# A change to a kernel

A Trainium2 kernel in Tile. Each change is traced through the code before it is run; then its result is given, and at the end why.

## The inputs

From the reference program:

~~~python
D_MODEL = 2048
BATCH = 1
SEQ = 256
DEPTH = 2
N_MIXERS = 2
HEAD_DIM = 128
EPS = 1e-6
FOX_HEADS = D_MODEL // HEAD_DIM
FOX_BLOCK = 128
DIL_PATTERNS = ((128, 1), (512, 4), (2048, 16))
N_GROUPS = len(DIL_PATTERNS)
DIL_SPAN = 128
DIL_HEADS = D_MODEL // (2 * HEAD_DIM)
DIL_V_DIM = D_MODEL // DIL_HEADS
ALIBI_MAX_EXP = 8.0
D_FF = 4 * D_MODEL
N_FOX_LAYERS = (DEPTH + 1) // 2
N_DIL_LAYERS = DEPTH // 2
kernel_name = "fox_dilated_hybrid_trunk"
_drawn_inputs = setup_inputs
def setup_inputs(seed: int = 0) -> dict:
    key = jax.random.key(seed)
    ks = jax.random.split(key, 16)
    D = D_MODEL
    nrm = lambda k, shape, fan_in: jax.random.normal(k, shape, jnp.float32) * fan_in ** -0.5
    x = jax.random.normal(ks[0], (BATCH, SEQ, D), jnp.float32)
    fox_qkv = nrm(ks[1], (N_FOX_LAYERS, D, 3 * FOX_HEADS * HEAD_DIM), D)
    fox_fg = 0.1 * nrm(ks[2], (N_FOX_LAYERS, D, FOX_HEADS), D)
    fox_w_in = jnp.concatenate([fox_qkv, fox_fg], axis=-1)
    fox_b_f = 3.0 + 0.1 * jax.random.normal(ks[3], (N_FOX_LAYERS, FOX_HEADS), jnp.float32)
    fox_q_gain = 1.0 + 0.02 * jax.random.normal(ks[4], (N_FOX_LAYERS, HEAD_DIM), jnp.float32)
    fox_k_gain = 1.0 + 0.02 * jax.random.normal(ks[5], (N_FOX_LAYERS, HEAD_DIM), jnp.float32)
    fox_w_out = nrm(ks[6], (N_FOX_LAYERS, FOX_HEADS * HEAD_DIM, D), FOX_HEADS * HEAD_DIM)
    dil_cols = 2 * N_GROUPS * DIL_HEADS * HEAD_DIM + DIL_HEADS * DIL_V_DIM
    dil_w_in = nrm(ks[7], (N_DIL_LAYERS, D, dil_cols), D)
    dil_q_gain = 1.0 + 0.02 * jax.random.normal(ks[8], (N_DIL_LAYERS, N_GROUPS, HEAD_DIM), jnp.float32)
    dil_k_gain = 1.0 + 0.02 * jax.random.normal(ks[9], (N_DIL_LAYERS, N_GROUPS, HEAD_DIM), jnp.float32)
    dil_w_out = nrm(ks[10], (N_DIL_LAYERS, DIL_HEADS * DIL_V_DIM, D), DIL_HEADS * DIL_V_DIM)
    mix_norm_g = 1.0 + 0.02 * jax.random.normal(ks[11], (DEPTH, D), jnp.float32)
    mlp_norm_g = 1.0 + 0.02 * jax.random.normal(ks[12], (DEPTH, D), jnp.float32)
    mlp_w_up = nrm(ks[13], (DEPTH, D, D_FF), D)
    mlp_w_down = nrm(ks[14], (DEPTH, D_FF, D), D_FF)
    return {"x": x, "fox_w_in": fox_w_in, "fox_b_f": fox_b_f, "fox_q_gain": fox_q_gain,
            "fox_k_gain": fox_k_gain, "fox_w_out": fox_w_out, "dil_w_in": dil_w_in,
            "dil_q_gain": dil_q_gain, "dil_k_gain": dil_k_gain, "dil_w_out": dil_w_out,
            "mix_norm_g": mix_norm_g, "mlp_norm_g": mlp_norm_g,
            "mlp_w_up": mlp_w_up, "mlp_w_down": mlp_w_down}
def setup_inputs(seed=0):
    import zlib
    import numpy as np
    out = dict(_drawn_inputs(seed))
    spreads = {}
    factors = {'fox_b_f': 23.272,
     'fox_q_gain': 8.0,
     'fox_k_gain': 8.0,
     'dil_q_gain': 8.0,
     'dil_k_gain': 8.0,
     'mix_norm_g': 4.687}
    for name, (base, spread) in spreads.items():
        noise = np.random.default_rng([zlib.crc32(name.encode()), seed]).standard_normal(out[name].shape)
        drawn = base * np.exp(spread * noise) if base else spread * noise
        out[name] = __import__('jax').numpy.asarray(drawn.astype(out[name].dtype))
    for name, factor in factors.items():
        out[name] = (out[name] * factor).astype(out[name].dtype)
    return out
~~~

## The kernel

This version passes the check below. Parts that the changes do not touch are left out, as marked.

~~~python
import math
from contextlib import ExitStack
import concourse.bass as bass
import concourse.tile as tile
from concourse import mybir
from concourse.masks import make_identity
from concourse._compat import with_exitstack
F32 = mybir.dt.float32
F32R = mybir.dt.float32r
I32 = mybir.dt.int32
AF = mybir.ActivationFunctionType
ALU = mybir.AluOpType
AX = mybir.AxisListType
PSUM = bass.MemoryType.PSUM
P = 128
D = 2048
S = 256
NT = S // P
NC = 512
NX = D // NC
KC = D // P
DFF = 4 * D
FH = 16
DH = 8
EPS = 1e-6
BIG = 1e30
SCALE = 128.0 ** -0.5
DILATION = (1, 4, 16)
SPAN = 128
N_SLOPES = 3 * DH
RAW_BUFS = 5
W_BUFS = 5
W_SUB = 2
RAW_SUB = 2
# ... lines 35 to 48 stand in the diff
        self.live = []
        self.done = set()
        self.running = False
        self.each_step = None
    def spawn(self, gen):
        self.live.append([self.now, None, gen])
        if not self.running:
            self._run()
    def _run(self):
        self.running = True
        for job in list(self.live):
            while job[0] <= self.now and (job[1] is None or job[1] in self.done):
                try:
                    got = next(job[2])
                except StopIteration:
                    self.live.remove(job)
                    break
                if isinstance(got, int):
                    job[0], job[1] = self.now + got, None
# ... lines 68 to 72 left out
    def tick(self):
        self.now += 1
        self._run()
        self.each_step()
    def need(self, key):
        tries = 0
        while key not in self.done:
            self.tick()
            tries += 1
            assert tries < 10000, key
@with_exitstack
def trunk(ctx: ExitStack, tc, x, fox_w_in, fox_b_f, fox_q_gain, fox_k_gain, fox_w_out, dil_w_in,
          dil_q_gain, dil_k_gain, dil_w_out, mix_norm_g, mlp_norm_g, mlp_w_up, mlp_w_down, out):
# ... lines 86 to 93 stand in the diff
        while at and traced[at - 1] is not pinned["last"]:
            at -= 1
        for i in traced[at:]:
            before = pinned.get(i.engine)
            if before is not None:
                tc.add_manual_dep(
                    i, before.name,
                    mybir.DependencyInfo(mybir.DependencyClass.NoSync, mybir.DependencyReason.DATA),
                    reason="in the order of the trace")
            pinned[i.engine] = i
        pinned["last"] = traced[-1]
    const = ctx.enter_context(tc.tile_pool(name="const", bufs=1))
    act = ctx.enter_context(tc.tile_pool(name="act", bufs=1))
    wpool = ctx.enter_context(tc.tile_pool(name="wpool", bufs=1))
# ... lines 108 to 114 stand in the diff
    pinned["last"] = nc.gpsimd.memset(warm, 0.0).ins
    jobs.each_step = pin
    ident = const.tile([P, P], F32, name="ident")
# ... lines 118 to 124 stand in the diff
        for _ in range(times):
            nc.tensor.matmul(spare, zeros[:, 0:P], zeros, start=True, stop=True)
    wake(7)
    gain = const.tile([P, 4 * KC + 8], F32, name="gain")
    MLP_G, FOX_G, DIL_G = 2 * KC + 8, 2 * KC, 2 * KC + 2
    def gain_rows(name, sources):
        rows = work.tile([2 * KC + 8, P], F32, tag="s", name=name, bufs=S_BUFS)
        at = 0
        for src in sources:
            nc.sync.dma_start(rows[at:at + src.shape[0], :], src)
            at += src.shape[0]
        return rows[0:at, :]
    def gain_columns(name, rows, at):
        n = rows.shape[0]
        ps = ps_tp.tile([P, 512], F32, tag="tp", name=f"ps_{name}")
        nc.tensor.transpose(ps[:, :n], rows, ident[:n, :n])
        nc.vector.tensor_copy(gain[:, at:at + n], ps[:, :n])
# ... lines 142 to 145 left out
    wfs = work.tile([P, KC, 2 * FH], F32R, tag="t1", name="wfs")
    tables = {}
    def distances():
        di = work.tile([P, 3 * P], I32, tag="s", name="di", bufs=S_BUFS)
# ... lines 150 to 152 left out
    def more_constants():
        yield 5
        wf = work.tile([P, KC, FH], F32, tag="t2", name="wf")
        nc.sync.dma_start(wf, fox_w_in[0][:, 3 * D:3 * D + FH].rearrange("(c p) n -> p c n", p=P))
        nc.sync.dma_start(bf, fox_b_f.to_broadcast([P, FH]))
        rows = gain_rows("g_rest", [fox_q_gain, fox_k_gain, dil_q_gain[0], dil_k_gain[0],
# ... lines 159 to 161 left out
        nc.scalar.copy(wfs[:, :, 0:FH], wf)
        nc.vector.tensor_sub(wfs[:, :, FH:2 * FH], wf, wfs[:, :, 0:FH].bitcast(F32))
        jobs.done.add("wf")
        yield 1
        gain_columns("g_rest", rows, FOX_G)
# ... lines 167 to 169 left out
        mask = work.tile([P, 3 * P], F32, tag="t0", name="mask")
# ... lines 171 to 174 left out
        jobs.done.add("mask")
    def dilation_tables():
        yield ("n1", "halves")
        di = distances()
        yield 4
        df = work.tile([P, 3 * P], F32, tag="s", name="df", bufs=S_BUFS)
        nc.vector.tensor_copy(df, di)
        for g, r in enumerate(DILATION):
            t = work.tile([P, 3 * P], F32, tag=f"t{g}", name=f"dist{g}")
            ok = work.tile([P, 3 * P], F32, tag="s", name=f"ok{g}", bufs=S_BUFS)
# ... lines 185 to 188 left out
            if r > 1:
                ri = work.tile([P, 3 * P], I32, tag="s", name=f"ri{g}", bufs=S_BUFS)
                nc.vector.tensor_scalar(ri, di, r - 1, None, ALU.bitwise_and)
                nc.vector.tensor_copy(t, ri)
                nc.vector.tensor_scalar(t, t, 0.0, None, ALU.is_equal)
                nc.vector.tensor_mul(ok, ok, t)
                yield 4
            nc.vector.tensor_mul(t, df, ok)
            nc.vector.tensor_scalar(ok, ok, -BIG, BIG, ALU.mult, ALU.add)
            nc.vector.tensor_add(t, t, ok)
            tables[g] = t
            jobs.done.add(("table", g))
            yield 4
# ... lines 202 to 215 stand in the diff
                add(w, (a * P, b * P), cols)
    def add_out(w):
        add_group(*((w, [(n * NC, NC)]) for n in range(3)), parts=OUT_PARTS)
        for n in range(3, NX):
            add(w, (0, D), [(n * NC, NC)])
    for j in range(4):
# ... lines 222 to 243 stand in the diff
    add_mlp(0)
    for q4 in range(4):
        heads = [[(c, 2 * P), (3 * DH * P + c, 2 * P)] for c in (g * DH * P + q4 * 2 * P for g in range(3))]
        value = [(6 * DH * P + q4 * NC, NC)]
        if q4 == 0:
            add_group((dil_w_in[0], value), (dil_w_in[0], heads[0]))
        for cols in heads[1:] if q4 == 0 else heads + [value]:
            add(dil_w_in[0], (0, D), cols)
    add_out(dil_w_out[0])
    add_mlp(1)
    issued = {}
    def move(dst, src):
        nc.sync.dma_start(dst, src)
# ... lines 257 to 277 stand in the diff
        i = state["split"]
        if i >= len(units):
            return
        hi = wpool.tile([P, W_SUB, NC], F32R, tag="wh", name=f"wh{i}", bufs=W_BUFS)
        lo = wpool.tile([P, W_SUB, NC], F32R, tag="wl", name=f"wl{i}", bufs=W_BUFS)
        splits.append((hi, lo))
        state["split"] += 1
        for part in parts:
            split_part(i, part)
# ... lines 287 to 330 stand in the diff
    def by_column(acc, apart=NC // 2):
        return acc.rearrange("p (b n h) -> p b h n", n=apart, h=2)
# ... lines 333 to 341 stand in the diff
            hi, lo = (in_turn(w[:, i, :]) for w in splits[used[0]])
            ah, al = lhs(k)
            for t in range(NT):
                tok = slice(t * P, (t + 1) * P)
                first, last = k == 0, k == KC - 1
# ... lines 347 to 365 stand in the diff
            for n, post in enumerate(posts):
                if a == 0:
                    banks.append(new(n))
                steps(banks[n], range(a, b))
                if b == KC:
                    jobs.spawn(post(banks[n]))
    def last_product(keys, lhs, ready):
        parts = [(0, slice(0, NC)), (1, slice(0, S)), (1, slice(S, NC))]
        acc = sums() + [ps_tp.tile([P, NC], F32, tag="tp", name="last")]
        begin = used[0]
        steps = [(k, x) for k in range(KC // 2) for x in range(len(parts))]
        steps += [(k, x) for x in range(len(parts)) for k in range(KC // 2, KC)]
        for k, x in steps:
            jobs.need(keys(k))
            t, cols = parts[x]
            hi, lo = (in_turn(w[:, k % W_SUB, :])[:, 0, cols.start // 2:cols.stop // 2, :]
                      for w in splits[begin + k // W_SUB])
            ah, al = lhs(k)
            tok = slice(t * P, (t + 1) * P)
            first, last = k == 0, k == KC - 1
            to = acc[x][:, 0:cols.stop - cols.start]
            nc.tensor.matmul(to, ah[:, tok], hi, start=first, stop=False)
            nc.tensor.matmul(to, ah[:, tok], lo, start=False, stop=False)
            nc.tensor.matmul(to, al[:, tok], hi, start=False, stop=last)
            if last:
                ready(to, t, cols)
            if k < KC // 2 and x == len(parts) - 1:
                if k % W_SUB == W_SUB - 1:
                    split()
                jobs.tick()
    hT = {}
    rstd = {}
    def norm_begin(tag):
        rstd[tag] = small.tile([P, NT], F32, tag="rstd", name=f"rstd_{tag}", bufs=2)
        hT[tag] = [None] * (KC // 2)
        return small.tile([P, NT, NX], F32, tag="ssp", name=f"ssp_{tag}", bufs=2)
    def transposed_by_dma(tag, col, n):
        tiles = []
        for t in range(NT):
            if tag != "n2" and n == 2:
                if t == 0:
                    both = work.tile([P, 3, 3 * P], F32, tag="sd", name=f"turned_{tag}_{n}", bufs=1)
                tile_ = both.rearrange("p a b -> p (a b)")[:, t * NC:(t + 1) * NC]
            else:
                tile_ = work.tile([P, NC], F32, tag="w", name=f"turned_{tag}_{n}_{t}", bufs=6)
            blocks = dram.tile([4, 32, 4, P], F32, tag="blocks", name=f"blocks_{tag}_{n}_{t}", bufs=4)
            nc.vector.transpose(tile_.rearrange("p (j b r) -> p b j r", j=4, b=4),
                                xt[n][:, t, :].rearrange("p (b j c) -> p b j c", j=4, c=32))
            for i in range(4):
                move(blocks[:, :, i, :].rearrange("j c x -> c j x"),
                     tile_[32 * i:32 * i + 32].rearrange("p (j x) -> p j x", j=4))
            tiles.append((tile_, blocks))
        yield 3
        for tile_, blocks in tiles:
            move(tile_, blocks.rearrange("j c i x -> (j c) (i x)"))
        yield 11 if n else 9
        for half in range(2):
            pr = n * 2 + half
            both = act.tile([P, 2, 2, S], F32R, tag="hT", name=f"hT_{tag}_{pr}", bufs=KC // 2)
            for i in range(2):
                gc = gain[:, col + pr * 2 + i:col + pr * 2 + i + 1]
                for t in range(NT):
                    src = tiles[t][0].rearrange("p (i b r) -> p b i r", i=4, b=4)[:, half * 2 + i]
                    hi, lo = (both[:, i, x, t * P:(t + 1) * P].rearrange("p (i r) -> p i r", i=4) for x in range(2))
                    nc.scalar.activation(hi, src, AF.Copy, scale=gc)
                    nc.vector.scalar_tensor_tensor(lo, src, gc, hi.bitcast(F32), ALU.mult, ALU.subtract)
            hT[tag][pr] = both
            jobs.done.add((tag, pr))
            yield 1
    def token_sums(tag):
        to = work.tile([P, 4, P], F32, tag="vw", name=f"room_{tag}", bufs=1)
        for pr in range(KC // 2):
            yield (tag, pr)
            yield clear(4)
            whole = hT[tag][pr]
            nc.vector.tensor_add(to.rearrange("p (i t) n -> p i (t n)", i=2), whole[:, :, 0, :].bitcast(F32),
                                 whole[:, :, 1, :].bitcast(F32))
            a12, a22, a11, a21 = (to[:, i, :] for i in range(4))
            nc.vector.tensor_add(a21, a21, a22)
            nc.vector.tensor_sub(a11, a11, a21)
            nc.vector.tensor_add(to[:, 0:2, :], to[:, 0:2, :], a11.unsqueeze(1).to_broadcast([P, 2, P]))
            yield 2
            hi, lo = (work.tile([P, 4, P], F32R, tag=SUM_TAGS[2 * pr + x], name=f"sums_{tag}_{pr}_{x}", bufs=1)
# ... lines 449 to 454 left out
    sumT = {}
    def norm_chain(tag, col, n, ssp, wait, later):
# ... lines 457 to 459 left out
        else:
            for half in range(2):
                pr = n * 2 + half
                both = act.tile([P, 2, 2, S], F32R, tag="hT", name=f"hT_{tag}_{pr}", bufs=KC // 2)
# ... lines 464 to 491 left out
    def lhs_h(tag):
        def get(k):
            both = hT[tag][k // 2]
            return both[:, k % 2, 0, :], both[:, k % 2, 1, :]
# ... lines 496 to 498 left out
    def qk_chain(acc, tag, key, parts):
# ... lines 500 to 513 left out
        for t in range(NT):
# ... lines 515 to 521 left out
            blocks = dram.tile([4, 32, 4, P], F32, tag="blocks", name=f"blocks_{key}_{t}", bufs=4)
# ... lines 523 to 532 left out
        for t in range(NT):
            subs = []
            for n, (c, nh, gcol, (whole, hi, lo)) in enumerate(parts):
                keys = hi.shape[2] == S
                src = qn[t].rearrange("p i (h r) -> p h i r", h=4)[:, c // P:c // P + nh]
                to = sq[0].rearrange("p (n i x) -> p n i x", n=2, i=2)[:, n] if t else whole
# ... lines 539 to 541 left out
                at = slice(t * P, (t + 1) * P) if keys else slice(0, P)
                a, b = (x[:, :, at].rearrange("p i (h n) -> p i h n", h=2) for x in (hi, lo))
                of = to.rearrange("p i (n h) -> p i h n" if keys else "p i (h n) -> p i h n", h=2)
# ... lines 545 to 550 left out
    def v_chain(acc, tag, key, dst):
        yield (tag, "rstd")
        whole, v_hi, v_lo = dst
        by_rstd = [rstd[tag][:, t:t + 1] for t in range(NT)]
        nc.scalar.activation(halves(v_hi), by_column(acc[0]), AF.Copy, scale=by_rstd[0])
        nc.scalar.activation(halves(whole), by_column(acc[1]), AF.Copy, scale=by_rstd[1])
# ... lines 557 to 563 left out
    def pv(pt_sb, vt, cols, o_hi, o_lo, name, apart):
        for i, c in enumerate(cols):
            if i:
                yield 1
            po = ps_sc.tile([P, 512], F32, tag="sc", name=f"po_{name}_{i}")
            whole, v_hi, v_lo = vt
# ... lines 570 to 574 left out
            hi, lo = (o.rearrange("p (b n) -> p b n", b=2) for o in (o_hi[i], o_lo[i]))
# ... lines 576 to 578 left out
    def p_turned(p, name, landing):
        turned = work.tile([P, 4, 3, 32], F32, tag="s", name=f"turned_{name}", bufs=S_BUFS)
        nc.vector.transpose(turned.rearrange("p j b r -> p b j r"), p.rearrange("p (b j c) -> p b j c", b=3, c=32))
        blocks = dram.tile([4, 32, 4, 3 * 32], F32, tag="pblocks", name=f"pblocks_{name}", bufs=4)
# ... lines 583 to 589 left out
    def p_split(turned, name):
        both = work.tile([P, 2, S], F32R, tag="pT", name=f"pT_{name}", bufs=1)
        p_hi, p_lo = both[:, 0], both[:, 1]
        first = turned.rearrange("p i b r -> p b i r")[:, 0:2]
        hi, lo = (x.rearrange("p (b i r) -> p b i r", b=2, i=4) for x in (p_hi, p_lo))
# ... lines 595 to 598 left out
    def heads_pairs(name, slot):
        whole = work.tile([P, 2, 2, P], F32, tag=f"qkw{slot}", name=f"{name}w", bufs=1)
# ... lines 601 to 603 left out
    def values(name):
        whole = work.tile([P, NC], F32, tag="vw", name=f"{name}w", bufs=1)
# ... lines 606 to 616 left out
    def gate(tag):
        pf = ps_sc.tile([2 * FH, 2 * S], F32, tag="sc", name="pf")
        for k in range(KC):
            both = hT[tag][k // 2][:, k % 2]
            nc.tensor.matmul(pf, wfs[:, k, :], both.rearrange("p x s -> p (x s)"), start=k == 0, stop=k == KC - 1)
        jobs.spawn(gate_chain(tag, pf))
    def gate_chain(tag, pf):
# ... lines 624 to 634 left out
        pft = ps_sc.tile([P, NT, 2 * FH], F32, tag="sc", name="pft")
# ... lines 636 to 642 left out
        neg = small.tile([P, NT, FH], F32, tag="g_n", name="g_n", bufs=1)
# ... lines 644 to 663 left out
        pc = ps_sc.tile([P, NT, FH], F32, tag="sc", name="pc")
# ... lines 665 to 669 left out
        pct = ps_sc.tile([FH, S], F32, tag="sc", name="pct")
# ... lines 671 to 677 left out
    def fox_head(j, hh, qT, kT, vt):
        h = 4 * j + hh
        at = ((3, 7, 12, 16) if j == 3 else (3, 8, 18, 22))[hh]
# ... lines 681 to 694 left out
        ps = ps_sc.tile([P, 512], F32, tag="sc", name=f"sc_f{h}")
# ... lines 696 to 714 left out
        turned = yield from p_turned(s, f"f{h}", 5 if j == 3 else 6)
        yield ("fv", j)
        pt_sb = yield from p_split(turned, f"f{h}")
        yield 2 if j == 3 or hh == 3 else 3
        if ("f", j) not in oT:
            oT["f", j] = tuple(
                act.tile([P, 4, S], F32R, tag=f"aT{x}", name=f"oTf{x}_{h}", bufs=KC // 4) for x in "hl")
        hi, lo = oT["f", j]
        yield from pv(pt_sb, vt, [hh * P], [hi[:, hh, :]], [lo[:, hh, :]], f"f{h}", int(j < 3))
        jobs.done.add(("of", h))
    def dil_head(q4, i, qTs, kTs, vt):
# ... lines 726 to 729 left out
        s = work.tile([P, 3, 3 * P], F32, tag="sd", name=f"sd{h}", bufs=1)
        for g in range(3):
            yield ("table", g)
            ps = ps_sc.tile([P, 512], F32, tag="sc", name=f"sc_d{h}_{g}")
# ... lines 734 to 741 left out
        spans = [slice(0, P), slice(P, 3 * P)]
# ... lines 743 to 750 left out
        p = work.tile([P, 3 * P], F32, tag="s", name=f"p_d{h}", bufs=S_BUFS)
# ... lines 752 to 755 left out
        turned = yield from p_turned(p, f"d{h}", 6 if q4 == 3 else 10)
        yield ("dv", q4)
        pt_sb = yield from p_split(turned, f"d{h}")
        yield 2 if q4 == 3 else 5
        if ("d", q4) not in oT:
            oT["d", q4] = tuple(
                act.tile([P, 4, S], F32R, tag=f"aT{x}", name=f"oTd{x}_{h}", bufs=KC // 4) for x in "hl")
        hi, lo = (x[:, 2 * i:2 * i + 2] for x in oT["d", q4])
        yield from pv(pt_sb, vt, [i * S, i * S + P], [hi[:, 0, :], hi[:, 1, :]], [lo[:, 0, :], lo[:, 1, :]], f"d{h}", int(q4 < 3))
        jobs.done.add(("od", h))
    def dilated(tag):
        for q4 in range(4):
            qTs, kTs = zip(*(heads_pairs(f"d{q4}_{g}", g) for g in range(3)))
# ... lines 769 to 774 left out
            if q4 == 0:
                in_group(lambda n: sums(), lambda acc, ks: product_steps(acc, keys_h(tag), lhs_h(tag), ks),
                         [value_post, heads_post(0)])
            for g in range(1 if q4 == 0 else 0, 3):
                product(keys_h(tag), lhs_h(tag), heads_post(g))
            for i in range(2):
                jobs.spawn(dil_head(q4, i, qTs, kTs, vt))
            if q4:
                product(keys_h(tag), lhs_h(tag), value_post)
    def add_chain(acc, n, then, ready, scale, late):
        yield scale and (scale, "rstd") or 0
        for t in range(NT):
            at = halves(xt[n][:, t, :])
            if late:
                for h in range(2):
                    of, bufs = ("bias", 2) if t == 0 else (("t0", "t2")[h], 1)
# ... lines 791 to 798 stand in the diff
            else:
                nc.vector.tensor_add(at, at, by_column(acc[t]))
            if ready is not None:
                ready(n, t)
        if then is not None:
            jobs.spawn(then(n))
        yield 0
    def final_add(n, tag):
        def ready(acc, t, cols):
            at = halves(xt[n][:, t, :])[:, 0, :, cols.start // 2:cols.stop // 2]
            sums = acc.rearrange("p (n h) -> p h n", h=2)
            nc.vector.scalar_tensor_tensor(at, sums, rstd[tag, 2][:, t:t + 1], at, ALU.mult, ALU.add)
            dst = out[0][t * P:(t + 1) * P, n * NC:(n + 1) * NC].rearrange("p (h n) -> p h n", h=2)
            (nc.scalar if cols.start else nc.sync).dma_start(dst[:, :, cols.start // 2:cols.stop // 2], at)
        return ready
    def out_proj(keys, lhs, then=None, ready=None, scale=None, group=0, parts=OUT_PARTS, late=False):
        posts = [lambda acc, n=n: add_chain(acc, n, then, ready, scale, late) for n in range(NX)]
        if group:
            in_group(lambda n: sums(*(() if n < 2 else (ps_sc, "sc") if scale else (ps_tp, "tp"))),
                     lambda acc, ks: product_steps(acc, keys(0), lhs, ks), posts[0:group], parts)
        for n in range(group, NX):
            if ready is not None and n == NX - 1:
                last_product(keys(n), lhs, final_add(n, scale))
            else:
                product(keys(n), lhs, posts[n])
    def store(n, t):
        nc.sync.dma_start(out[0][t * P:(t + 1) * P, n * NC:(n + 1) * NC], xt[n][:, t, :])
    def up_chain(acc, key, n, aT):
        yield 0
        rows = [work.tile([P, NC], F32, tag="w", name=f"a_{key}_{n}_{t}", bufs=6) for t in range(NT)]
        for t in range(NT):
            nc.scalar.activation(halves(rows[t]), by_column(acc[t]), AF.Relu)
# ... lines 831 to 866 stand in the diff
            nc.vector.tensor_sub(al, src, ah.bitcast(F32))
# ... lines 868 to 882 stand in the diff
        nc.vector.tensor_sub(c12, c12, p5)
        yield 1
# ... lines 885 to 936 stand in the diff
                    if n == NX - 1 and k:
# ... lines 938 to 946 stand in the diff
        ssp = norm_begin(tag)
# ... lines 948 to 954 stand in the diff
        hold(xt[n])
        nc.sync.dma_start(xt[n][:, :, lo:hi], xv[:, :, n * NC + lo:n * NC + hi])
    load_x(0, 0, P)
    mix_rows = gain_rows("g_mix", [mix_norm_g.rearrange(per_chunk, p=P)])
    load_x(0, P, 2 * P)
    nc.sync.dma_start(first_raw[:, 1, :], first_w[:, 1, :])
    load_x(0, 2 * P, NC)
    raws.append(first_raw)
    state["raw"] += 1
    load()
    issued["paced"] = True
    for what in (lambda: load_x(1), load, load, lambda: load_x(2), load):
        what()
    gain_columns("g_mix", mix_rows, 0)
    row_blocks = [slice(i, i + 1) for i in range(W_SUB)]
    split(())
    split_part(0, row_blocks[0])
    jobs.spawn(first(0))
    split_part(0, row_blocks[1])
    next_load()
    split(())
# ... lines 976 to 979 left out
    def opening():
# ... lines 981 to 984 left out
        split(row_blocks)
        yield 1
        split()
        for _ in range(5):
            yield 2
            split()
        yield 1
        del issued["opening"]
        while state["split"] - used[0] < W_BUFS:
            yield 4
            split()
    for n in range(1, NX):
        jobs.spawn(first(n))
    jobs.spawn(opening())
    jobs.spawn(more_constants())
    tag = "n0"
    for j in range(4):
        qT, kT = zip(*(heads_pairs(f"f{j}_{i}", i) for i in range(2)))
# ... lines 1003 to 1005 left out
        if j == 0:
            jobs.need("wf")
# ... lines 1008 to 1010 left out
        for hh in range(4):
            jobs.spawn(fox_head(j, hh, qT, kT, vt))
        product(keys_h(tag), lhs_h(tag), lambda acc: v_chain(acc, tag, ("fv", j), vt))
    out_proj(lambda n: lambda k: ("of", k),
             lambda k: (oT["f", k // 4][0][:, k % 4, :], oT["f", k // 4][1][:, k % 4, :]),
             normed("n1", MLP_G), group=3)
    jobs.spawn(dilation_tables())
    mlp("n1", then=normed("n2", KC))
    dilated("n2")
    out_proj(lambda n: lambda k: ("od", k // 2),
             lambda k: (oT["d", k // 4][0][:, k % 4, :], oT["d", k // 4][1][:, k % 4, :]),
             normed("n3", MLP_G + KC), group=3)
    mlp("n3", ready=store)
    while jobs.live:
        jobs.tick()
_INS = ["x", "fox_w_in", "fox_b_f", "fox_q_gain", "fox_k_gain", "fox_w_out", "dil_w_in", "dil_q_gain",
        "dil_k_gain", "dil_w_out", "mix_norm_g", "mlp_norm_g", "mlp_w_up", "mlp_w_down"]
_OUTS = [((1, 256, 2048), "float32")]
def kernel(**inputs):
# ... lines 1030 to 1032 left out
    from concourse import mybir as _mybir
    from concourse.bass_utils import run_bass_kernel_spmd as _run
    nc = _bacc.Bacc("TRN2", target_bir_lowering=False, num_devices=1)
    arrays, args = {}, []
    for name in _INS:
        a = _np.ascontiguousarray(inputs[name])
        arrays[f"in_{name}_dram"] = a
        args.append(nc.dram_tensor(f"in_{name}_dram", a.shape, _mybir.dt.from_np(a.dtype), kind="ExternalInput").ap())
    for i, (shape, dtype) in enumerate(_OUTS):
        dt = _mybir.dt.from_np(_np.dtype(dtype))
        args.append(nc.dram_tensor(f"out_{i}_dram", shape, dt, kind="ExternalOutput").ap())
# ... lines 1044 to 1048 left out
~~~

## The check

Each version is built for the chip and then run in the instruction-level simulator with its race detector on. The run must end, and the outputs must be finite and agree with the reference within bounds. A version can fail by a data race, a semaphore race, a deadlock, NaN or inf, wrong values, a read of memory that it has not written, or a refusal by the build. The simulator fills memory that was never written with NaN and refuses most reads of bytes that still belong to an earlier tile. Tile gives a tile its slot at its first write; tiles of one tag take their slots in the order in which the code first writes them, while other ready work may be reordered; a deadlock over slots is found when the kernel is built.

## Change 1, to the kernel above

~~~diff
--- before.py
+++ after.py
@@ -35,14 +35,29 @@
 PARTS = ((0, 12), (12, 16))
 OUT_PARTS = ((0, 12), (12, 14), (14, 16))
 S_BUFS = 5
-DOWN_PARTS = ((0, 8), (8, 16))
 LAST_DOWN_PARTS = ((0, 8), (8, 12), (12, 16))
 HC = NC // 2
-SEVEN = ((0, 0, 2, 5), (1, 0, 0, 4), (2, 0, 1, 0), (3, 0, 7, 6), (0, 1, 5, 3), (1, 1, 6, 2), (2, 1, 4, 1))
+PRODUCTS = (((0, 1, 5), (1, 0, 0)), ((2, 0, 1), (3, 1, 3)), ((4, 0, 2), (5, 1, 6)))
 SUM_TAGS = ("kh3", "kl3", "kh4", "kl4", "kh5", "kl5", "q0", "q1", "q2", "qkw0", "qkw1", "qkw2", "vh", "vl", "pT", "t1")
-BETWEEN = (-6, -5, -4, -2, 0, 1, 2, 3, 7, 8, 9, 10, 11, 12, 13, 15, 18, 19, 21, 22, 23, 24, 25, 26)
-FIRST_BETWEEN = (0, 1, 2, 3, 4, 5, 6, 8, 11, 12, 13, 14, 15, 16, 17, 18, 22, 23, 25, 26, 27, 28, 29, 30)
-LAST_BETWEEN = (-10, -9, -8, -6, -5, -4, -3, -1, 3, 4, 5, 6, 7, 8, 9, 11, 14, 15, 16, 17, 18, 19, 20, 22, 25, 27, 28, 30, 31, 32, 33, 35)
+WIDE = ((1, 0), (2, 0), (2, 2), (3, 0), (3, 2))
+WIDE_FROM = 17
+UP_ALONE = ((2, 3), (2, 3), (), ())
+def wide_slots():
+    todo = []
+    for b, n in WIDE:
+        todo += [(b, n, what, pr) for pr in range(KC // 2) for what in range(3)] + [None]
+        todo += [(b, n, 3, pr) for pr in range(0, KC // 2, 2)] + [None]
+    count = WIDE_FROM
+    while todo:
+        room = full = 2 if count % 8 == 7 else 1
+        while todo and room:
+            slot = todo.pop(0)
+            if slot is not None:
+                yield count, slot
+                room -= 1
+            elif room < full:
+                break
+        count += 1
 class Jobs:
     def __init__(self):
         self.now = 0
@@ -86,8 +101,9 @@
     nc = tc.nc
     jobs = Jobs()
     pinned = {}
+    shift = [0]
     def clear(steps):
-        return steps + (jobs.now + steps + 1) % 2
+        return steps + (jobs.now + steps + 1 + shift[0]) % 2
     def pin():
         traced = nc.cur_bb.bb.instructions
         at = len(traced)
@@ -108,7 +124,7 @@
     work = ctx.enter_context(tc.tile_pool(name="work", bufs=1))
     small = ctx.enter_context(tc.tile_pool(name="small", bufs=8))
     dram = ctx.enter_context(tc.tile_pool(name="dram", bufs=1, space=bass.MemoryType.DRAM))
-    ps_acc = ctx.enter_context(tc.tile_pool(name="ps_acc", bufs=4, space=PSUM))
+    ps_acc = ctx.enter_context(tc.tile_pool(name="ps_acc", bufs=2, space=PSUM))
     ps_tp = ctx.enter_context(tc.tile_pool(name="ps_tp", bufs=2, space=PSUM))
     ps_sc = ctx.enter_context(tc.tile_pool(name="ps_sc", bufs=2, space=PSUM))
     warm = small.tile([P, 1], F32, tag="warm", name="warm", bufs=1)
@@ -118,7 +134,7 @@
     make_identity(nc, ident)
     mhalf = const.tile([P, 8], F32, name="mhalf")
     nc.gpsimd.memset(mhalf, -0.5)
-    spare = ps_acc.tile([P, NC], F32, tag="acc", name="spare")
+    spare = ps_acc.tile([P, NC], F32, tag="acc0", name="spare")
     zeros = work.tile([P, NC], F32R, tag="w", name="zeros", bufs=6)
     nc.vector.memset(zeros.bitcast(F32), 0.0)
     def wake(times):
@@ -202,14 +218,33 @@
     plan = []
     units = []
     woven = {"count": 0, "due": {}, "do": None}
+    def pair_of(w, r, cols):
+        at, pieces = 0, []
+        for c, width in cols:
+            pieces.append(((slice(0, RAW_SUB), slice(at, at + width)),
+                           w[r:r + RAW_SUB * P, c:c + width].rearrange("(c p) n -> p c n", p=P)))
+            at += width
+        return pieces
     def add(w, rows, cols):
         for r in range(rows[0], rows[1], RAW_SUB * P):
             units.append((len(plan), "rows"))
-            plan.append((w, r, cols))
-            for at in woven["due"].get(woven["count"], ()):
-                units.extend(((len(plan), "quarters"), (len(plan), "sums")))
-                plan.append(at)
+            plan.append(pair_of(w, r, cols))
+            for slot in woven["due"].get(woven["count"], ()):
+                add_slot(*slot)
             woven["count"] += 1
+    def add_slot(w, c, what, pr):
+        r = pr * RAW_SUB * P
+        if what == 3:
+            units.append((len(plan), "rows"))
+            plan.append([((slice(0, RAW_SUB), slice(0, NC)),
+                          w[r:r + 2 * RAW_SUB * P, c:c + NC].rearrange("(c q p) n -> p c q n", p=P, q=RAW_SUB)[:, :, 0])])
+            return
+        if what == 0:
+            woven["at"] = len(plan)
+            for columns in ((NC, 0), (0, NC)):
+                plan.append([((k, slice(0, NC)), w[r + k * P:r + k * P + P, c + columns[k]:c + columns[k] + NC])
+                             for k in range(RAW_SUB)])
+        units.append((woven["at"], ("crossed", "differences", "sums")[what]))
     def add_group(*chunks, parts=PARTS):
         for a, b in parts:
             for w, cols in chunks:
@@ -222,22 +257,18 @@
         for part in range(3):
             add(fox_w_in[0], (0, D), [(part * D + j * NC, NC)])
     add_out(fox_w_out[0])
-    def in_halves():
-        for b in range(1, 4):
-            for i, at in enumerate((FIRST_BETWEEN, BETWEEN, LAST_BETWEEN)[b - 1]):
-                yield 40 * b - 8 + at, b, i // 8, i % 8
     def add_mlp(l):
         woven["count"] = 0
-        for at, b, n, pr in in_halves():
-            woven["due"].setdefault(at, []).append((mlp_w_up[l], pr * RAW_SUB * P, [(b * D + n * NC, NC)]))
+        for at, (b, n, what, pr) in wide_slots():
+            woven["due"].setdefault(at, []).append((mlp_w_up[l], b * D + n * NC, what, pr))
         for b in range(4):
             if b == 0:
                 add_group(*((mlp_w_up[l], [(n * NC, NC)]) for n in range(2)))
-            for n in ((2, 3), (3,), (3,), ())[b]:
+            for n in UP_ALONE[b]:
                 add(mlp_w_up[l], (0, D), [(b * D + n * NC, NC)])
             down = mlp_w_down[l][b * D:(b + 1) * D]
-            together = 3 if b == 3 else 2
-            add_group(*((down, [(n * NC, NC)]) for n in range(together)), parts=LAST_DOWN_PARTS if b == 3 else DOWN_PARTS)
+            together = 3 if b == 3 else 0
+            add_group(*((down, [(n * NC, NC)]) for n in range(together)), parts=LAST_DOWN_PARTS)
             for n in range(together, NX):
                 add(down, (0, D), [(n * NC, NC)])
         woven["due"] = {}
@@ -257,21 +288,17 @@
     def hold(whole):
         if "paced" in issued:
             nc.gpsimd.memset(whole, 0.0)
-    state = {"raw": 0, "split": 0}
+    state = {"raw": 0, "split": 0, "done": 0}
     raws, splits = [], []
     def load():
         i = state["raw"]
         if i >= len(plan):
             return
-        w, r, cols = plan[i]
         t = wpool.tile([P, RAW_SUB, NC], F32, tag="raw", name=f"raw{i}", bufs=RAW_BUFS)
-        at = 0
-        for c, width in cols:
-            src = w[r:r + RAW_SUB * P, c:c + width].rearrange("(c p) n -> p c n", p=P)
+        for (k, columns), src in plan[i]:
             hold(t)
-            for rows in [slice(k, k + 1) for k in range(RAW_SUB)] if i == 1 else [slice(0, RAW_SUB)]:
-                nc.sync.dma_start(t[:, rows, at:at + width], src[:, rows])
-            at += width
+            for rows in [slice(x, x + 1) for x in range(RAW_SUB)] if i == 1 else [None]:
+                nc.sync.dma_start(t[:, k if rows is None else rows, columns], src if rows is None else src[:, rows])
         raws.append(t)
         state["raw"] += 1
     def split(parts=(slice(0, W_SUB),)):
@@ -287,44 +314,25 @@
         if parts:
             next_load()
     def split_part(i, part):
-        nonlocal summing
         n, of = units[i]
         raw, (hi, lo) = raws[n], splits[i]
-        if of == "sums":
-            raw = quarters.pop()
-        if of == "quarters":
-            flat_hi, flat_lo, flat = (x.rearrange("p k n -> p (k n)")[:, 0:3 * HC] for x in (hi, lo, raw))
-            nc.scalar.copy(flat_hi, flat)
-            for _ in summing or sum_quarters(n):
-                pass
-            summing = None
-            nc.vector.tensor_sub(flat_lo, flat, flat_hi.bitcast(F32))
-            return
+        if of == "crossed":
+            sums_of[0] = work.tile([P, RAW_SUB, NC], F32, tag="sd", name=f"quarters{n}", bufs=1)
+            nc.vector.tensor_sub(sums_of[0], raw, raws[n + 1][:, 1, :].unsqueeze(1).to_broadcast([P, RAW_SUB, NC]))
+        elif of != "rows":
+            raw = sums_of[0]
         nc.scalar.copy(hi[:, part, :], raw[:, part, :])
-        coming = i + 1 < len(units) and units[i + 1][1] == "quarters"
-        if coming:
-            summing = sum_quarters(units[i + 1][0])
-            next(summing)
         nc.vector.tensor_sub(lo[:, part, :], raw[:, part, :], hi[:, part, :].bitcast(F32))
-        if coming:
-            next(summing)
-    quarters, summing = [], None
-    def sum_quarters(n):
-        raw = raws[n]
-        t = work.tile([P, 2, NC], F32, tag="sd", name=f"quarters{n}", bufs=1)
-        neg, c, d = t[:, 0, HC:NC], t[:, 1, 0:HC], t[:, 1, HC:NC]
-        nc.vector.tensor_sub(t[:, 0, :].rearrange("p (q n) -> p q n", q=2),
-                             raw.rearrange("p k n -> p (k n)")[:, HC:3 * HC].rearrange("p (q n) -> p q n", q=2),
-                             raw[:, 1, HC:NC].unsqueeze(1).to_broadcast([P, 2, HC]))
-        yield
-        nc.vector.tensor_add(c, raw[:, 0, HC:NC], neg)
-        yield
-        nc.vector.tensor_sub(d, raw[:, 0, 0:HC], c)
-        quarters.append(t)
+        if of == "differences":
+            nc.vector.tensor_add(raw[:, 0, :], raws[n][:, 0, :], raw[:, 1, :])
+            nc.vector.tensor_sub(raw[:, 1, :], raws[n + 1][:, 0, :], raw[:, 0, :])
+    sums_of, spent = [None], set()
     def next_load():
-        n = units[state["split"] - 1][0]
-        whole = state["split"] == len(units) or units[state["split"]][0] != n
-        if whole and state["raw"] == n + RAW_BUFS:
+        n, of = units[state["split"] - 1]
+        spent.update({"rows": (n,), "differences": (n, n + 1)}.get(of, ()))
+        while state["done"] in spent:
+            state["done"] += 1
+        while state["raw"] < min(len(plan), state["done"] + RAW_BUFS):
             load()
     def in_turn(w, apart=NC // 2):
         return w.rearrange("p (b h n) -> p b n h", n=apart, h=2)
@@ -333,9 +341,13 @@
     def halves(t, apart=NC // 2):
         return t.rearrange("p (b h n) -> p b h n", n=apart, h=2)
     used = [0]
-    def sums(pool=ps_acc, tag="acc"):
+    turn = {"next": 0, "only": None}
+    def sums(pool=ps_acc, tag=None):
+        if tag is None:
+            tag = f"acc{turn['next'] if turn['only'] is None else turn['only']}"
+            turn["next"] = 1 - turn["next"]
         return [pool.tile([P, NC], F32, tag=tag, name=f"acc{used[0]}_{t}") for t in range(NT)]
-    def product_steps(acc, keys, lhs, steps):
+    def product_steps(acc, keys, lhs, steps, post=None):
         for k in steps:
             jobs.need(keys(k))
             i = k % W_SUB
@@ -347,19 +359,23 @@
                 nc.tensor.matmul(acc[t], ah[:, tok], hi, start=first, stop=False)
                 nc.tensor.matmul(acc[t], ah[:, tok], lo, start=False, stop=False)
                 nc.tensor.matmul(acc[t], al[:, tok], hi, start=False, stop=last)
+            if post is not None and k == KC - 1:
+                jobs.spawn(post(acc))
             if i == W_SUB - 1:
                 used[0] += 1
                 if "opening" not in issued:
                     split()
             jobs.tick()
             if i == W_SUB - 1 and woven["do"]:
-                for what in woven["due"].get(woven["count"], ()):
-                    woven["do"](*what)
+                for slot in woven["due"].get(woven["count"], ()):
+                    woven["do"](*slot)
                 woven["count"] += 1
     def product(keys, lhs, post):
         acc = sums()
-        product_steps(acc, keys, lhs, range(KC))
-        jobs.spawn(post(acc))
+        at_once = turn["only"] is not None
+        product_steps(acc, keys, lhs, range(KC), post if at_once else None)
+        if not at_once:
+            jobs.spawn(post(acc))
     def in_group(new, steps, posts, parts=PARTS):
         banks = []
         for a, b in parts:
@@ -791,8 +807,6 @@
                     y = work.tile([P, HC], F32, tag=of, name=f"y_{scale}_{n}_{t}_{h}_{used[0]}", bufs=bufs)
                     nc.scalar.activation(y, by_column(acc[t])[:, 0, h, :], AF.Copy, scale=rstd[scale, 2][:, t:t + 1])
                     nc.gpsimd.dma_start(xt[n][:, t, h * HC:h * HC + HC], y, accum_op=ALU.add)
-                if t == 0:
-                    yield clear(1)
                 continue
             if scale:
                 nc.vector.scalar_tensor_tensor(at, by_column(acc[t]), rstd[scale, 2][:, t:t + 1], at, ALU.mult, ALU.add)
@@ -831,36 +845,36 @@
         yield clear(1)
         def squared(t):
             nc.scalar.activation(rows[t], rows[t], AF.Square)
-            return [rows[t]]
+            return rows[t]
         yield from turn_up(squared, key, n, aT)
-    def turn_up(squared, key, n, aT, free=None, then=None):
-        tiles = []
+    def turn_up(squared, key, n, aT, free=None, behind=None):
+        held = []
         for t in range(NT):
             a = squared(t)
             yield 1
             tile_ = work.tile([P, NC], F32, tag="w", name=f"turned_{key}_{n}_{t}", bufs=6)
-            blocks = dram.tile([4, 32, 4, P], F32, tag="blocks", name=f"blocks_{key}_{n}_{t}", bufs=4)
-            per = 4 // len(a)
-            for i, piece in enumerate(a):
-                nc.vector.transpose(tile_.rearrange("p (j b r) -> p b j r", j=4, b=4)[:, per * i:per * i + per],
-                                    piece.rearrange("p (b j c) -> p b j c", j=4, c=32))
+            blocks = dram.tile([4, 32, 4, P], F32, tag="held", name=f"held_{key}_{n}_{t}", bufs=16)
+            nc.vector.transpose(tile_.rearrange("p (j b r) -> p b j r", j=4, b=4),
+                                a.rearrange("p (b j c) -> p b j c", j=4, c=32))
             for i in range(4):
                 move(blocks[:, :, i, :].rearrange("j c x -> c j x"),
                      tile_[32 * i:32 * i + 32].rearrange("p (j x) -> p j x", j=4))
-            tiles.append((tile_, blocks))
+            held.append(blocks)
             yield 1
-        if then:
-            jobs.done.add(then)
-        for tile_, blocks in tiles:
-            yield 2
-            move(tile_, blocks.rearrange("j c i x -> (j c) (i x)"))
-        yield clear(6)
         if free:
             yield free
-            yield clear(0)
+        tiles = []
+        for t, blocks in enumerate(held):
+            yield 2
+            tiles.append(work.tile([P, NC], F32, tag="w", name=f"back_{key}_{n}_{t}", bufs=6))
+            move(tiles[t], blocks.rearrange("j c i x -> (j c) (i x)"))
+        yield clear(6)
+        if behind:
+            yield behind
         hi, lo = (act.tile([P, 4, S], F32R, tag=f"aT{x}", name=f"aT{x}_{key}_{n}", bufs=KC // 4) for x in "hl")
-        for t in range(NT):
-            src = tiles[t][0].rearrange("p (i b r) -> p b i r", i=4, b=4)
+        jobs.done.add((key, "room", n))
+        for t in range(NT):
+            src = tiles[t].rearrange("p (i b r) -> p b i r", i=4, b=4)
             ah, al = (x[:, :, t * P:(t + 1) * P].rearrange("p b (i r) -> p b i r", i=4) for x in (hi, lo))
             nc.scalar.copy(ah, src)
             yield 1
@@ -868,15 +882,15 @@
             yield 1
         aT[n] = (hi, lo)
         jobs.done.add((key, n))
-    def halves_chain(banks, key, n, aT, free, then):
+    def wide_chain(banks, tag, b, n, aT):
+        key = f"{tag}a{b}"
         yield 0
-        c = [[work.tile([P, HC], F32, tag="s", name=f"c_{key}_{n}_{t}_{i}", bufs=S_BUFS) for i in range(2)] for t in range(NT)]
-        (c11, c12), (c21, c22) = ([x.rearrange("p (h n) -> p h n", h=2) for x in both] for both in c)
-        p1, p2, p3, p4, p5, p6, p7 = (by_column(banks[b][:, HC * h:HC * h + HC], HC // 2)[:, 0] for b, h, _, _ in SEVEN)
-        nc.scalar.copy(c11, p1)
+        tiles = [work.tile([P, NC], F32, tag="w", name=f"c_{key}_{n}_{i}", bufs=6) for i in range(3)]
+        c12, c21, c22 = (halves(x) for x in tiles)
+        p1, p3, p7, p5, p6, p4 = (by_column(x) for x in banks)
+        nc.scalar.copy(c12, p1)
         yield 1
-        nc.vector.tensor_sub(c12, c11, p6)
-        nc.vector.tensor_add(c11, p2, c11)
+        nc.vector.tensor_sub(c12, c12, p6)
         nc.vector.tensor_add(c21, p7, c12)
         yield 1
         nc.vector.tensor_sub(c22, c21, p5)
@@ -885,52 +899,63 @@
         nc.vector.tensor_add(c12, p3, c12)
         nc.vector.tensor_add(c21, p4, c21)
         yield clear(1)
-        def squared(t):
-            for x in c[t]:
+        def squared(*rows):
+            def of(t):
                 for f in (AF.Relu, AF.Square):
-                    nc.scalar.activation(x, x, f)
-            return c[t]
-        yield from turn_up(squared, key, n, aT, free, then)
-    def slice_steps(tag, banks, pr):
-        (bh, bl), (th, tl) = splits[used[0]:used[0] + 2]
-        for i, (bank, half, w, a) in enumerate(SEVEN):
-            hi, lo = (in_turn((t if w > 3 else x)[:, w % 4 // 2, HC * (w % 2):HC * (w % 2) + HC], HC // 2)[:, 0]
-                      for x, t in ((bh, th), (bl, tl)))
+                    nc.scalar.activation(rows[t], rows[t], f)
+                return rows[t]
+            return of
+        jobs.spawn(turn_up(squared(tiles[0], tiles[2]), key, n + 1, aT, (tag, "free", b - 1, n + 1), (key, "room", n)))
+        yield (key, "crossed", n)
+        first = work.tile([P, NC], F32, tag="w", name=f"c_{key}_{n}_3", bufs=6)
+        nc.scalar.activation(halves(first), p1, AF.Relu)
+        yield clear(1)
+        if (b, n) == WIDE[-1]:
+            jobs.done.add((tag, "halves"))
+        yield from turn_up(squared(first, tiles[1]), key, n, aT, (tag, "free", b - 1, n))
+    def slot_steps(tag, banks, what, pr):
+        hi, lo = splits[used[0]]
+        for bank, i, a, of in [(0, i, 4, pr + i) for i in range(2)] if what == 3 else [(*x, pr) for x in PRODUCTS[what]]:
+            wh, wl = (in_turn(w[:, i, :]) for w in (hi, lo))
             if a < 4:
-                ah, al = (x[:, a, :] for x in sumT[tag, pr])
+                ah, al = (x[:, a, :] for x in sumT[tag, of])
             else:
-                ah, al = (hT[tag][pr][:, a % 2, x, (a - 4) // 2 * P:((a - 4) // 2 + 1) * P] for x in range(2))
-            to = banks[bank][:, HC * half:HC * half + HC]
-            nc.tensor.matmul(to, ah, hi, start=pr == 0 and not half, stop=False, skip_group_check=True)
-            nc.tensor.matmul(to, ah, lo, start=False, stop=False, skip_group_check=True)
-            nc.tensor.matmul(to, al, hi, start=False, stop=pr == KC // 2 - 1, skip_group_check=True)
-            if i == 2 or i == 6:
-                used[0] += 1
-                split()
-                jobs.tick()
+                ah, al = (hT[tag][of][:, a % 2, x, (a - 4) // 2 * P:((a - 4) // 2 + 1) * P] for x in range(2))
+            alone = {"skip_group_check": bank == 0}
+            nc.tensor.matmul(banks[bank], ah, wh, start=what < 3 and of == 0, stop=False, **alone)
+            nc.tensor.matmul(banks[bank], ah, wl, start=False, stop=False, **alone)
+            nc.tensor.matmul(banks[bank], al, wh, start=False, stop=of == KC // 2 - 1, **alone)
+        used[0] += 1
+        split()
+        shift[0] ^= 1
+        jobs.tick()
     def mlp(tag, **after):
         aTs = [{} for b in range(4)]
         banks = []
-        def one(b, n, pr):
-            if pr == 0:
-                banks[:] = [pool.tile([P, NC], F32, tag=of, name=f"halves_{tag}_{b}_{n}_{i}")
-                            for pool, of in ((ps_tp, "tp"), (ps_sc, "sc")) for i in range(2)]
-            jobs.need(("sums", tag, pr))
-            slice_steps(tag, banks, pr)
-            if pr == KC // 2 - 1:
-                jobs.spawn(halves_chain(list(banks), f"{tag}a{b}", n, aTs[b], (tag, "free", b - 1, n),
-                                        (tag, "halves") if (b, n) == (3, 3) else None))
+        def one(b, n, what, pr):
+            if what == 0 and pr == 0:
+                banks[:] = [pool.tile([P, NC], F32, tag=of, name=f"wide_{tag}_{b}_{n}_{of}{i}")
+                            for pool, of in ((ps_tp, "tp"), (ps_sc, "sc"), (ps_acc, f"acc{1 - turn['only']}")) for i in range(2)]
+            if what < 3:
+                jobs.need(("sums", tag, pr))
+            slot_steps(tag, banks, what, pr)
+            if what == 2 and pr == KC // 2 - 1:
+                jobs.spawn(wide_chain(list(banks), tag, b, n, aTs[b]))
+            if what == 3 and pr == KC // 2 - 2:
+                jobs.done.add((f"{tag}a{b}", "crossed", n))
         jobs.spawn(token_sums(tag))
         woven.update(count=0, do=one, due={})
-        for at, *what in in_halves():
-            woven["due"].setdefault(at, []).append(what)
+        for at, slot in wide_slots():
+            woven["due"].setdefault(at, []).append(slot)
         for b in range(4):
             key = f"{tag}a{b}"
             aT = aTs[b]
             posts = [lambda acc, n=n, key=key, aT=aT: up_chain(acc, key, n, aT) for n in range(4)]
             if b == 0:
+                only = turn["next"]
                 in_group(lambda n: sums(), lambda acc, ks: product_steps(acc, keys_h(tag), lhs_h(tag), ks), posts[0:2])
-            for n in ((2, 3), (3,), (3,), ())[b]:
+                turn["only"] = only
+            for n in UP_ALONE[b]:
                 product(keys_h(tag), lhs_h(tag), posts[n])
             def chunks(n):
                 def at(k):
@@ -938,9 +963,11 @@
                         jobs.done.add((tag, "free", b, k // 4 - 1))
                     return key, k // 4
                 return at
+            if b == 3:
+                turn.update(next=turn["only"], only=None)
             out_proj(chunks,
                      lambda k: (aT[k // 4][0][:, k % 4, :], aT[k // 4][1][:, k % 4, :]),
-                     scale=tag, group=3 if b == 3 else 2, parts=LAST_DOWN_PARTS if b == 3 else DOWN_PARTS, **(after if b == 3 else {"late": True}))
+                     scale=tag, group=3 if b == 3 else 0, parts=LAST_DOWN_PARTS, **(after if b == 3 else {"late": True}))
             jobs.done.add((tag, "free", b, NX - 1))
         woven["do"] = None
     def normed(tag, col, wait=lambda n: 2, later=lambda n: 2):
@@ -948,7 +975,7 @@
         return lambda n: norm_chain(tag, col, n, ssp, wait(n), later(n))
     first = normed("n0", 0, lambda n: (0, 3, 5, 9)[n], lambda n: (13, 12, 9, 7)[n])
     first_raw = wpool.tile([P, RAW_SUB, NC], F32, tag="raw", name="raw0", bufs=RAW_BUFS)
-    first_w = plan[0][0][0:RAW_SUB * P, 0:NC].rearrange("(c p) n -> p c n", p=P)
+    first_w = fox_w_in[0][0:RAW_SUB * P, 0:NC].rearrange("(c p) n -> p c n", p=P)
     nc.scalar.dma_start(first_raw[:, 0, :], first_w[:, 0, :])
     nc.scalar.activation(warm, warm, AF.Exp)
     def load_x(n, lo=0, hi=NC):
~~~

### Trace

1. The hunks, in order.
- Constants: `DOWN_PARTS`, `SEVEN` and the three `BETWEEN` tables go; `PRODUCTS`, `WIDE`, `UP_ALONE` and `wide_slots()` arrive.
- `clear` gains `shift[0]`.
- `ps_acc` goes from one tag with 4 banks to `acc0`/`acc1` with 2 each; `spare` uses `acc0`.
- `plan` entries become lists of pieces; `add_slot` adds "crossed", "differences", "sums" and "rows" units.
- `add_mlp`: down products of b<3 are no longer grouped.
- `load`, `split_part`, `next_load`: tag `raw` (5), tag `sd` (1), a `spent` set.
- `sums`, `product_steps`, `product`: tag turn, post spawned at k=15.
- `add_chain`: the yield between the two t goes.
- `turn_up`: DRAM tag `held` (16), and new `back_` tiles in tag `w` (6).
- `halves_chain` becomes `wide_chain`: three `w` tiles, later a fourth; `slot_steps` uses six banks.
- `mlp`: the matching schedule; `first_w` now comes straight from `fox_w_in`.

2. PSUM space. `acc0` 2 + `acc1` 2 + `tp` 2 + `sc` 2 = 8 banks, the whole of PSUM. The sum fits.

3. Is a bank reused before its reader is traced? With `turn["only"]` set, every product uses one tag of two banks. `if post is not None and k == KC - 1: jobs.spawn(post(acc))` runs the post at once. `up_chain` starts with `yield 0` and copies both banks; late `add_chain` now copies both without a yield, once rstd is there. The next product writes afterwards. Closed by those lines.

4. Crossed accumulation in bank 0. `what==0` opens it with `start` at pr=0; `what==3` adds with `start=False`. Nothing else starts a group in that bank, so by the Trainium skill's PSUM page its has_written bits stay set. p1 is copied when `wide_chain` is spawned, before the first `what==3` matmul, and p1+p2 is read after "crossed". Closed.

5. Weights. "crossed" reads `raws[n]` and `raws[n + 1]`. A "crossed" slot plans two entries, and `done` stays at n until "differences" puts both in `spent`. `load` keeps 5 ahead of `done`, so n+1 is loaded. `sums_of[0]` is written at "crossed", rewritten at "differences" after lo has been computed, and read at "sums". One unit is used per slot. Closed.

6. Schedule, by hand. A product is 8 counts. Per `mlp`: up b=0 takes 0–31, down b=0 32–63, up b=1 64–79, down b=1 80–111, down b=2 112–143, down b=3 144–175. `wide_slots` gives one slot per count, two where count % 8 == 7.
- (1,0): 17 to 41, its 24th slot at 38.
- (2,0): 42 to 67, the 24th at 63, where the `None` breaks.
- (2,2): 68 to 92, the 24th at 88.
- (3,0): 93 to 117, the 24th at 113.
- (3,2): 118 to 142, the 24th at 138.
The slots of b=1 end at 41, before 80, those of b=2 at 92, before 112, and those of b=3 at 142, before 144, so no `need` waits for an undone slot. Each last `what==3` slot has two product ticks before the next wide's first write, so `first` is traced in time.

7. `held`: at most four turn_ups wait for one b, which is 8 tiles of this DRAM tag. Closed.

8. Tag `w` has six slots. Can seven tiles be live in trace order? First candidate, counts 104–113, with t=0 at the start of down b=1's last product; a pair costs two product ticks and one slot tick. `if n == NX - 1 and k:` publishes free 0, 1, 2 at k=4, 8, 12, which are t=6, 12, 18; free 3 follows at 25. The back tiles of b=2 then live [9,18],[11,20]; [15,24],[17,26]; [21,30],[23,32]; [28,37],[30,39], ends possibly one later. `wide_chain` for (3,0) starts at t=31 and writes its tiles at 31, 32, 33. At 33 that is 3 + 2 + at most 1 = 6. It fits.

9. Second candidate: down b=2's last product, counts 136–143, t=0 at its start. Slots 22, 23, 24 of (3,2) fall on 136, 137, 138. All keys of b=2 are done, so no idle ticks come in.
- t=6: k=4 publishes ("free", 2, 0). The turn_up of b=3 n=0, parked on `yield free` since about count 117, resumes at the tick to 7.
- t=9: after `yield 2`, `back_..._0_0` is first written by its `move`.
- t=9: the slot at 138 ends with `jobs.tick()`, then `wide_chain` is spawned and `nc.scalar.copy(c12, p1)` writes its first tile.
- t=10: `c21` is written. t=11: `c22` is written, and `back_..._0_1`. Five are live.
- t=12: k=8 publishes ("free", 2, 1); b=3 n=1 resumes at 13.
- t=12: `wide_chain` adds p3 and p4, then `yield clear(1)`, which gives 13 or 14.
- t=13 or 14: it spawns the turn_up of n=3. `spawn` inside `_run` only appends, so that job starts at 14 or 15 with the squaring of `tiles[0]`.
- t=15: `back_..._1_0` is first written. Six are live.
- t=15 or 16: the turn_up of n=3 allocates `turned_..._3_0` and writes it with `nc.vector.transpose`. That is the seventh. If both fall on t=15, the n=1 job stands earlier in `live` and goes first.

10. Does any of the six end before then? Back tiles of n=0: `yield clear(6)` from 11 gives 17 or 18, and their `nc.scalar.copy(ah, src)` and `tensor_sub(al, src, ...)` come only after that. `back_..._1_0` is read still later. `c12` is `tiles[0]`, the input of the blocked transpose itself. `c22` is `tiles[2]`, transposed two steps later. `c21` is `tiles[1]`, kept until ("crossed", n), which the slot at count 142 publishes. None is released. `clear`'s parity only moves the transpose between 15 and 16, both before 17.

11. Could reordering save it? `pin` records a dependency from each instruction to the earlier one on the same engine. Every one of the six tiles needs a vector instruction to finish: the two `tensor_sub`s of n=0, the one of n=1, the transposes of `c21` and `c22`, and for `c12` the blocked transpose. All the others are traced behind the blocked transpose on the vector engine. First writes within tag `w` also keep code order, so the transpose cannot take a slot ahead of `back_..._1_0`. The cycle is closed.

12. Old code on this point: `turn_up` moved back into the tile it had turned, and the slice results lived in tag `s`. Now three results plus fresh back tiles share `w`, still with `bufs=6`. The larger load is real.

13. Weighing. PSUM turn-taking, crossed accumulation and weight slots close on printed lines. The `w` count reaches seven with six slots in the first `mlp` already, whichever way the parity falls, and slot deadlocks are found at build time. The forecast is a deadlock at `turned_n1a3_3_0`. The remaining doubt is a tick miscounted through the unprinted lines of `Jobs._run`.

Verdict before the run: it deadlocks (chance of passing: 14 in 100).

### Result

The version deadlocked.

~~~text
DeadlockException: Deadlock detected!
Tile turned_n1a3_3_0_8947 (needed by I-8949, InstStreamTranspose from kernel.py::857) is waiting for a slot of tag 'w' of pool 'work' (bufs=6); all of that tag's slots are held by back_n1a3_0_0_8869, back_n1a3_0_1_8895, back_n1a3_1_0_8945, c_n1a3_2_0_8871, c_n1a3_2_1_8872, c_n1a3_2_2_8873.
Tile acc412_0_9063 (needed by I-9065, InstMatmult from kernel.py::359) is waiting for a slot of tag 'acc1' of pool 'ps_acc' (bufs=2); all of that tag's slots are held by acc397_0_8779, acc397_1_8780.
If the tiles on a line above must be live at the same time, raise bufs= for their tag or give some of them another tag.
  line 1071, in kernel: with _tile.TileContext(nc) as tc:
~~~

## Trying a fix

Step 9 found this: turned_n1a3_3_0_8947 is its seventh tile, and the six holders listed under bufs=6 are its three back tiles and three c tiles. acc412_0_9063, waiting behind acc397, is the consequence. Slot `vw`, idle after `token_sums`, can take c_n1a3_2_1.

~~~diff
--- before.py
+++ after.py
@@ -886,5 +886,6 @@
         key = f"{tag}a{b}"
         yield 0
-        tiles = [work.tile([P, NC], F32, tag="w", name=f"c_{key}_{n}_{i}", bufs=6) for i in range(3)]
+        tiles = [work.tile([P, NC], F32, tag="vw" if i == 1 else "w", name=f"c_{key}_{n}_{i}", bufs=1 if i == 1 else 6)
+                 for i in range(3)]
         c12, c21, c22 = (halves(x) for x in tiles)
         p1, p3, p7, p5, p6, p4 = (by_column(x) for x in banks)
~~~

The longest-held result leaves `w`, so `turned_..._3_0` is the sixth tile; at t=17, four back tiles, c22 and `turned_..._3_1` again make six. `vw` already has this size, so no space is added. Its room tile is spent before any `wide_chain`, each c21 is transposed before the next, and `values` first writes `vw` after the MLP. The risk is a fault in later code that the deadlock hid. Chance of passing: 75 in 100.

The patched version passed the check.

The run confirms that the cycle in `w` is gone and that the `acc1` wait went with it; it was not run on a chip. The patch cures the fault for the check, adds no space and keeps the fresh back tiles. It gives up the `vw` slot, spare while the `wide_chain`s run. "`values` first writes `vw` after the MLP" holds for the dilated layer; the fox `values` likely write it before. The lines that call `values` and those that end each round of `token_sums` are left out, so the uses of `vw` around the patch are not shown in print; the run bears out only that they pass the check.

## Why change 1 failed

A slot is freed only after its tile's last use. If the last use of every holder of a tag comes at or behind an instruction which itself waits for a slot of that tag, the wait cannot end. That a tile takes its slot at its first write comes from the stated check, the order on each engine from `pin`.

Before the change, `turn_up` moved the blocks back into the tile that it had turned, and `halves_chain` kept its results in tag `s`. A parked `turn_up` therefore asked for no further slot of `w` on waking.

On a chip. The build stops while the instructions are being ordered, so no program exists and nothing reaches a chip.

The trace in hindsight. Steps 9 to 11 decided it, and they hold: they give the holders, the blocked tile and why no holder is released. The printed ids agree with the order in step 9: 8869 before 8871, and 8945 just before 8947.

The slot table of step 6 recounts: the 24th slots fall on 38, 63, 88, 113 and 138.

Step 8 stops at t=33 and leaves out the first `turned` tile of the (3,0) pair. With it the count is three results, two back tiles and one turned, still six.

The result settles the doubt of step 13 about a tick miscounted through the unprinted lines of `Jobs._run`. The `acc1` wait was not foreseen; it went away in the patched version, which changes nothing in PSUM, so it followed from the cycle in `w`.

To carry over. When a change moves chain results into a tag that other parked jobs also write, count the live tiles at each first write after those jobs wake, and where the slots run out check whether every holder's last use comes at or behind the blocked first write.
